# A change to a kernel

A Trainium2 kernel in raw Bass. Each change is traced through the code before it is run; then its result is given, and at the end why.

## The inputs

From the reference program:

~~~python
D_MODEL = 1024
BATCH = 1
SEQ = 512
DEPTH = 2
N_A_LAYERS = DEPTH // 2
N_B_LAYERS = DEPTH - N_A_LAYERS
HEAD_DIM = 64
RWKV_HEADS = D_MODEL // HEAD_DIM
DECAY_LORA = 64
AAA_LORA = 64
GATE_LORA = 160
ATTN_HEADS = D_MODEL // HEAD_DIM
KV_HEADS = 4
GROUP = ATTN_HEADS // KV_HEADS
WINDOW = 128
BLOCK = 128
D_FF = 2816
CONV_WIDTH = 3
RMS_EPS = 1e-6
GN_EPS = 64e-5
NEG_INF = -1e30
CHUNK = 64
Q_BLOCK = 128
N_BUCKETS = 32
MAX_DISTANCE = 128
A_HEADS = 4
A_HEAD_DIM = 64
A_V_DIM = 2 * A_HEAD_DIM
A_WIDTH = A_HEADS * A_V_DIM
B_HEADS = 8
B_HEAD_DIM = 64
B_WIDTH = B_HEADS * B_HEAD_DIM
IDX_HEADS = 8
IDX_DIM = 64
TOPK_MAX = 256
BIAS_HEADS = A_HEADS + B_HEADS
L0_WIDTH = A_WIDTH + B_WIDTH
L0_SIZES = (A_HEADS * 2 * A_HEAD_DIM, A_HEADS * 2 * A_HEAD_DIM, A_WIDTH,
            B_WIDTH, B_HEAD_DIM, B_HEAD_DIM,
            IDX_HEADS * IDX_DIM, IDX_DIM, IDX_HEADS,
            L0_WIDTH)
L0_COLS = sum(L0_SIZES)
C_HEADS = 16
C_NOPE = 64
C_ROPE = 32
C_V = 64
def setup_inputs(seed=0):
    out = dict(first_inputs(seed))
    for name, value in second_inputs(seed + 1).items():
        if name != "x":
            out[name + "_2"] = value
    return out
def setup_inputs(seed=0):
    import zlib
    import numpy as np
    out = dict(_drawn_inputs(seed))
    spreads = {}
    factors = {'w_decay1': 8.0,
     'w_decay2': 8.0,
     'sinks': 8.0,
     'conv_b': 3.357,
     'rel_bias_2': 3.871,
     'e_norm_2': 8.0,
     'e_lam_q1_2': 8.0,
     'e_lam_k1_2': 8.0,
     'e_lam_q2_2': 8.0,
     'e_lam_k2_2': 8.0,
     'e_subln_2': 8.0,
     'o_norm_2': 8.0,
     'o_q_norm_2': 8.0,
     'o_kv_norm_2': 8.0,
     'final_norm_2': 2.829}
    for name, (base, spread) in spreads.items():
        noise = np.random.default_rng([zlib.crc32(name.encode()), seed]).standard_normal(out[name].shape)
        drawn = base * np.exp(spread * noise) if base else spread * noise
        out[name] = __import__('jax').numpy.asarray(drawn.astype(out[name].dtype))
    for name, factor in factors.items():
        out[name] = (out[name] * factor).astype(out[name].dtype)
    return out
~~~

## The kernel

This version passes the check below. Parts that the changes do not touch are left out, as marked.

~~~python
from contextlib import ExitStack
import numpy as np
import concourse.bass as bass
from concourse import mybir
F32 = mybir.dt.float32
ALU = mybir.AluOpType
ACT = mybir.ActivationFunctionType
AX = mybir.AxisListType
P = 128
T = 512
D = 1024
KT = D // P
DFF = 2816
FT = DFF // P
# ... lines 15 to 56 left out
def consts_attn():
# ... lines 58 to 68 left out
    hot = np.zeros((P, 640))
    hot[t5_bucket(rel), np.arange(640)] = 1.0
    return {"ident": np.eye(P), "ones": np.ones((P, P)), "window": window, "late": late, "trig": trig, "hot": hot}
def packed(parts):
    at, n = {}, 0
    for name, a in parts.items():
        at[name] = (n, a.shape[1])
        n += a.shape[1]
    return at, np.concatenate([np.asarray(a, np.float32) for a in parts.values()], 1)
CR_AT, CR = packed(consts_rwkv())
CA_AT, CA = packed(consts_attn())
VEC = {}
_n = 0
for _name, _w in [("norm_g", 64), ("mu", 48), ("w0", 8), ("a0", 8), ("k_k", 8), ("k_a", 8), ("r_k", 8),
                  ("gn_g", 8), ("gn_b", 8), ("kv_g", 8), ("conv", 2 * 2 * FT * 4), ("e_norm", 8),
# ... lines 84 to 92 left out
assert CR_AT["ident"] == CA_AT["ident"] and CR_AT["ones"] == CA_AT["ones"]
# ... lines 94 to 97 left out
PLAIN = 4
SEVENS = FT - PLAIN
# ... lines 100 to 105 left out
    def at(self, turn, name):
        return turn * len(self.names) + (self.index[name] + 1)
# ... lines 108 to 116 left out
    def at(self, turn, name):
        return self.value[turn, name]
# ... lines 119 to 123 left out
    def __init__(self, sem, names, before=0):
        self.sem, self.names, self.before, self.next = sem, names, before, 0
    def at(self, layer, i, s, name):
        n = len(self.names)
        return i * (2 * n) + ((layer * SEVENS + s + self.before) * n + self.names.index(name) + 1)
# ... lines 129 to 132 left out
class Kernel:
    def __init__(self, nc, ctx, ins, out):
        self.nc, self.ins, self.out, self.ctx = nc, ins, out, ctx
        self.arena = ctx.enter_context(nc.sbuf_tensor("arena", [P, ARENA], F32))
        self.ps = ctx.enter_context(nc.psum_tensor("banks", [P, 8, T], F32))
        self.landed = [self.sem(f"slab_landed{s}") for s in range(RING)]
        self.used = [self.sem(f"slab_used{s}") for s in range(RING)]
# ... lines 140 to 145 left out
    def at(self, off, *shape):
        n = int(np.prod(shape))
        assert off + n <= ARENA, (off, shape)
        v = self.arena[:, off:off + n]
        return v if len(shape) == 1 else v.rearrange(
            "p (a b) -> p a b", a=shape[0]) if len(shape) == 2 else v.rearrange(
            "p (a b c) -> p a b c", a=shape[0], b=shape[1])
    def vec(self, name, col=0, n=1):
        return self.arena[:, VEC0 + VEC[name][0] + col:VEC0 + VEC[name][0] + col + n] if isinstance(col, int) \
            else self.arena[:, bass.ds(col + (VEC0 + VEC[name][0]), n)]
    def der(self, col, n=1):
        return self.arena[:, DER0 + col:DER0 + col + n] if isinstance(col, int) \
            else self.arena[:, bass.ds(col + DER0, n)]
    def const(self, at, name):
        o, n = at[name]
        return self.arena[:, CONST0 + o:CONST0 + o + n]
    def begun(self, ins, slot):
        ins.then_inc(self.used[1 - slot], 1)
# ... lines 164 to 187 left out
EARLY_DVE = ["sigmoid", "summed", "k2", "key_max", "key_inverse", "key_r0", "key_r1", "key_r2", "key_r3", "k_grown", "key_unit",
# ... lines 189 to 202 left out
class TimeMix:
    def __init__(self, k):
# ... lines 205 to 224 left out
        at = k.at
# ... lines 226 to 242 left out
        self.ident, self.ones = k.const(CR_AT, "ident"), k.const(CR_AT, "ones")
        self.eye, self.centre = k.const(CR_AT, "eye"), k.const(CR_AT, "centre")
# ... lines 245 to 249 left out
    def start_tensor(self, pe):
        k, ps, V, S = self.k, self.k.ps, self.start_dve, self.start_pe
# ... lines 252 to 256 left out
        for b in range(QB):
            ins = pe.matmul(ps[:, 7, b * P:b * P + P], self.factor[:, b:b + 1].broadcast_to([P, P]), self.ident, start=True,
# ... lines 259 to 275 left out
    def start_scalar(self, act, x_loaded):
# ... lines 277 to 283 left out
        A.done(act.activation(self.factor, k.ps[:, 6, 0:QB], ACT.Sqrt, bias=k.eps, scale=1.0 / D), "root")
    def hidden_scalar(self, act):
        ps, S = self.k.ps, self.start_pe
# ... lines 287 to 290 left out
        ps, S = self.k.ps, self.start_pe
# ... lines 292 to 294 left out
    def start_vector(self, dve, small):
# ... lines 296 to 306 left out
        for name, mix, cols in (("mu_w", 1, slice(0, HD)), ("mu_a", 4, slice(HD, P))):
            mu = k.vec("mu", mix * KT, KT).unsqueeze(2).broadcast_to([P, KT, HD])
# ... lines 309 to 320 left out
        dve.drain().then_inc(k.used[0], 1)
# ... lines 322 to 409 left out
    def token_sums(self, pe, bank, squares):
        heads = self.k.const(CR_AT, "heads")
# ... lines 412 to 415 left out
    def token_spread(self, pe, bank, factors):
        for b in range(QB):
            for h, rows in enumerate(self.HEADS):
                ins = pe.matmul(self.k.ps[rows, bank, b * P:b * P + P],
                                factors[:, 2 * b + h:2 * b + h + 1].broadcast_to([P, HD]), self.ident, start=b == 0,
# ... lines 421 to 428 left out
    def bonus_tensor(self, pe, n):
        pe.wait_ge(self.early_dve.sem, self.early_dve.at(n, "rk"))
        self.side_pe.done(pe.matmul(self.k.ps[:, 3, :], self.k.const(CR_AT, "head_ones"), self.t["RK"], start=True, stop=True),
# ... lines 432 to 445 left out
        ps, S, V, E, A = self.k.ps, self.level_pe, self.level_dve, self.early_dve, self.early_act
# ... lines 447 to 479 left out
        ps, S, V = self.k.ps, self.level_pe, self.level_dve
# ... lines 481 to 505 left out
        ps, S, V = self.k.ps, self.scan_pe, self.scan_dve
# ... lines 507 to 608 left out
    def early_scalar(self, act, n, names):
        k, ps, t = self.k, self.k.ps, self.t
        A, D_, V, S = self.early_act, self.dense_pe, self.early_dve, self.side_pe
# ... lines 612 to 614 left out
        for name in names:
# ... lines 616 to 623 left out
            elif name == "w":
                since(V, n - 1, "sigmoid")
                ins = act.activation(t["TH"], ps[:, 5, :], ACT.Tanh, bias=k.der(n), scale=0.5)
            elif name == "a":
                since(V, n - 1, "b")
                ins = act.activation(t["TA"], ps[:, 6, :], ACT.Tanh, bias=k.der(n + 8), scale=0.5)
            elif name == "blend":
                act.wait_ge(A.sem, A.at(n, "a"))
                since(V, n - 1, "k2")
                ins = act.activation(t["BL"], t["TA"], ACT.Identity, scale=k.der(n + 24), bias=k.der(n + 16))
            elif name == "decayed":
                since(V, n, "summed")
# ... lines 636 to 666 left out
    def y_root_scalar(self, act, n):
        act.wait_ge(self.tail_pe.sem, self.tail_pe.at(n, "var"))
        self.tail_act.done(act.activation(self.y_root, self.k.ps[:, 6, 0:8], ACT.Sqrt, bias=self.k.eps_gn, scale=1.0 / HD),
# ... lines 670 to 699 left out
    def early_vector(self, dve, n, names):
        k, ps, t, A, V, S = self.k, self.k.ps, self.t, self.early_act, self.early_dve, self.side_pe
# ... lines 702 to 710 left out
        for name in names:
# ... lines 712 to 714 left out
            elif name == "summed":
                own("sigmoid")
                since(A, n - 1, "grown")
                ins = dve.tensor_tensor_scan(t["CS"], k.const(CR_AT, "restart"), t["SG"], 0.0, ALU.mult, ALU.add)
# ... lines 719 to 763 left out
    def opening_vector(self, dve, n):
        k, ps, S, V = self.k, self.k.ps, self.level_pe, self.level_dve
        x, z = self.xz[:, :, 0, :, :], self.xz[:, :, 1, :, :]
        every = [P, 2, 4, CH]
        def over(a):
            return a.unsqueeze(1).unsqueeze(1).broadcast_to(every)
# ... lines 770 to 773 left out
        def grams(i, first, bank):
            mask = k.const(CR_AT, "gram_mask")[:, 0:P].unsqueeze(1).broadcast_to([P, 4, P])
# ... lines 776 to 784 left out
        V.done(dve.tensor_tensor(x, in_halves(ps[:, 1, :]), over(k.const(CR_AT, "levels")[:, 0:CH]), ALU.mult), "low")
# ... lines 786 to 793 left out
        for h, (rows, other) in enumerate(self.PLACES):
            first_t = k.const(CR_AT, "first_t")[rows].unsqueeze(1).unsqueeze(1).broadcast_to([HD, 2, 4, CH])
# ... lines 796 to 800 left out
    def levels_vector(self, dve, n, fill):
        k, ps, S, V = self.k, self.k.ps, self.level_pe, self.level_dve
        levels = k.const(CR_AT, "levels")
        for lv in LEVELS:
            mask = levels[:, lv * CH:lv * CH + CH].unsqueeze(1).broadcast_to([P, 4, CH])
# ... lines 806 to 820 left out
        ps, S, V = self.k.ps, self.scan_pe, self.scan_dve
# ... lines 822 to 873 left out
    def vector(self, dve, small):
# ... lines 875 to 877 left out
        in_scan = {0: ["summed"], 1: ["k2"], 4: ["key_max"], 7: ["key_inverse", "key_r0"], 8: ["key_r1", "key_r2"], 9: ["key_r3"],
# ... lines 879 to 895 left out
STREAM = {
    "w_hidden": (2, 0), "w_mix": (PAIRS, 27 * P), "w_o": (4, 16 * P),
    "up0": (FT, 16 * P), "down0": (8, FT * P), "kv": (2, 16 * P), "q": (8, 8 * P), "o_attn": (4, 16 * P),
    "up1": (FT, 16 * P), "down1": (8, FT * P),
    "e_in": (12, 16 * P), "e_diff": (4, 8 * P), "e_sparse": (4, 8 * P), "e_o": (4, 16 * P),
# ... lines 901 to 907 left out
def stream(sp, k, name, first=0, end=None):
    slabs, width = STREAM[name]
    def slab(i, s, source):
        sp.wait_ge(k.used[s], i + TURN[name])
        sp.dma_start(k.ring[s][:, 0:width], source).then_inc(k.landed[s], 16)
    if end is None:
        with sp.Fori(0, slabs // 2) as i:
            for s in range(2):
                slab(i, s, k.ins[name][bass.ds(2 * i + s, 1), :, :].rearrange("a p n -> p (a n)"))
# ... lines 917 to 919 left out
TILES = {"w_o": 4, "o_attn": 4, "e_in": 28, "e_o": 8, "o_in": 24, "o_o": 8}
BASE = {}
_n = 0
for _name, _tiles in TILES.items():
    BASE[_name] = _n
    _n += _tiles
class Linear:
    def __init__(self, k):
        self.k = k
        self.summed, self.copied = k.sem("tile_summed"), k.sem("tile_copied")
    def start(self, act):
        act.drain().then_inc(self.copied, 4)
    def slab(self, pe, name, i, s, source, tiles=2, kt=KT, ready=None):
        k, base = self.k, BASE[name]
        pe.wait_ge(k.landed[s], i * 16 + (TURN[name] + 1) * 16)
        for m in range(tiles):
# ... lines 936 to 944 left out
            ins.then_inc(self.summed, 1)
# ... lines 946 to 952 left out
    def tensor_begun(self, pe, mix):
# ... lines 954 to 956 left out
        for m in range(4):
# ... lines 958 to 963 left out
            ins.then_inc(self.summed, 1)
    def tensor_halves(self, pe, name, source, bridge, n, loaded=None):
        k, base = self.k, BASE[name]
# ... lines 967 to 992 left out
    def free_tensor(self, pe, name, j):
        pe.wait_ge(self.copied, BASE[name] + j + 1)
    def tile_tensor(self, pe, name, j, ring, m, slot, ready=None, fill=None):
# ... lines 996 to 1006 left out
        ins.then_inc(self.summed, 1)
    def tile_scalar(self, act, name, j, dst, function=ACT.Copy):
        act.wait_ge(self.summed, BASE[name] + j + 1)
        return act.activation(dst, self.k.ps[:, j % 4, 0:dst.shape[1]], function).then_inc(self.copied, 1)
    def tensor_after(self, pe, name, bridge, n):
        k, base = self.k, BASE[name]
# ... lines 1013 to 1015 left out
        for t in range(KT):
            bridge.wait_scaled(pe, n, t)
            for m in range(2):
# ... lines 1019 to 1022 left out
                if t == KT - 1:
                    ins.then_inc(self.summed, 1)
        bridge.sum_tensor(pe, n, "2")
        pe.wait_ge(k.landed[1], (TURN[name] + 1) * 16)
        for m in range(2):
# ... lines 1028 to 1035 left out
            ins.then_inc(self.summed, 1)
    def halves_after(self, pe, name, bridge, n, first_bank, summed, slot_begun):
# ... lines 1038 to 1056 left out
        for t in range(KT):
            bridge.wait_half(pe, n, 1, t)
            for m in range(2):
                ins = half_slab(0, 1, m, t)
                if t == KT - 1:
                    ins.then_inc(summed, 1)
        bridge.sum_tensor(pe, n, "2")
        for m in range(2):
# ... lines 1065 to 1070 left out
            ins.then_inc(summed, 1)
    def first_vector(self, dve, name, j, dst, bridge):
        dve.wait_ge(self.summed, BASE[name] + j + 1)
        dve.tensor_tensor(dst, self.k.ps[:, j, :], bridge.keep, ALU.mult).then_inc(self.copied, 1)
class Down:
    ORDER = [1, 0, 3, 2, 5, 4, 7, 6]
    def __init__(self, k, up):
        self.k, self.up = k, up
# ... lines 1079 to 1084 left out
        self.part = {n: k.at(HALF0 + i * T // 2, T // 2) for i, n in enumerate(names[1])}
        self.s = {n: k.at(SD0[n], FT // 2, P) for n in names[2]}
        self.actv = k.at(ACTV, FT, T)
        self.t = {"T1": self.actv[:, 0::2, HI]} | {f"T{i + 2}": up.cross[i] for i in range(3)}
    def raw(self, row, odd):
        return self.k.ring[row][:, 0:FT * P].rearrange("p (t c) -> p t c", t=FT)[:, odd::2, :]
    def tensor(self, pe, layer, bridge, n):
        k, ps, up = self.k, self.k.ps, self.up
        S, A, W, J = self.products, self.parts, self.weights, self.joined
        name, actv = f"down{layer}", self.actv
        gated, crossed = 2 + layer * FT, layer * FT * 2
        last = FT // 2 - 1
        def product(n, bank, w, x, first, waits=None, after=None):
            for t in range(FT // 2):
# ... lines 1099 to 1108 left out
        for q in range(4):
            turn = 4 * layer + q
            one, two = self.raw(0, 0), self.raw(0, 1)
            def even_ready(t):
                if q == 0 and t in (0, last):
                    pe.wait_ge(up.used, gated + FT - (1 if t else 3))
            def odd_ready(t):
                if q == 0 and t in (0, last):
                    pe.wait_ge(up.used, gated + FT - (0 if t else 2))
            def cross_ready(t):
                if q == 0 and t in (0, last):
                    pe.wait_ge(up.crossed, crossed + 2 * FT - (0 if t else 4))
# ... lines 1121 to 1164 left out
        S, A, J = self.products, self.parts, self.joined
# ... lines 1166 to 1193 left out
        k, S, W, turn = self.k, self.products, self.weights, 4 * layer + q
# ... lines 1195 to 1206 left out
        ps, S, A, J, o = self.k.ps, self.products, self.parts, self.joined, bridge.o[n]
# ... lines 1208 to 1225 left out
    def late_vector(self, dve, layer, bridge, n, name):
        ps, S, J, o, turn = self.k.ps, self.products, self.joined, bridge.o[n], 4 * layer + 3
        if name == "P5":
            dve.wait_ge(S.sem, S.at(turn, "P5"))
            J.done(dve.tensor_tensor(o[:, 7, HI], ps[:, 1, LO], self.part["u3"], ALU.add), "c22")
            J.done(dve.tensor_tensor(o[:, 6, HI], ps[:, 1, LO], self.part["u2"], ALU.add), "u4")
        else:
            dve.wait_ge(J.sem, J.at(turn, "u4"))
            dve.wait_ge(S.sem, S.at(turn, "P3"))
            J.done(dve.tensor_tensor(o[:, 6, HI], o[:, 6, HI], ps[:, 2, LO], ALU.add), "c12")
# ... lines 1236 to 1241 left out
def bridge_names():
    pe, act, dve = [], [], []
    for n, (kind, _) in enumerate(BRIDGES):
# ... lines 1245 to 1271 left out
        up = ["h0", "h1", "h2", "u0", "h3", "u1", "h4", "h5", "h6", "h7", "u2", "u3"]
        names_d += [up, ["u0", "u1"] + [f"h{m}" for m in range(KT)], up][n] if n < 3 else [f"h{m}" for m in range(KT)]
# ... lines 1274 to 1277 left out
class Bridge:
    def __init__(self, k, lin, down):
        self.k, self.lin, self.down = k, lin, down
# ... lines 1281 to 1309 left out
    def sum_tensor(self, pe, n, norm):
# ... lines 1311 to 1313 left out
        ones = self.k.const(CR_AT, "ones")
# ... lines 1315 to 1318 left out
    def spread_tensor(self, pe, n, norm):
# ... lines 1320 to 1322 left out
        for i, b in enumerate(blocks):
            ins = pe.matmul(self.k.ps[:, bank, b * P:b * P + P], r[:, i:i + 1].broadcast_to([P, P]),
                            self.k.const(CR_AT, "ident"), start=b == blocks[0], stop=b == blocks[-1])
        self.pe.done(ins, f"{n}.spread{norm}")
    def root_scalar(self, act, n, norm):
        (r, _), b = self.factors(norm), self.blocks(norm)
        act.wait_ge(self.pe.sem, self.pe.at(0, f"{n}.sum{norm}"))
        self.act.done(act.activation(r, self.k.ps[:, self.banks(n, norm)[0], b[0]:b[-1] + 1], ACT.Sqrt, bias=self.k.eps,
# ... lines 1331 to 1352 left out
    def scalar(self, act, n):
        k, lin, D_ = self.k, self.lin, self.dve
        kind, name = BRIDGES[n]
        base = BASE.get(name, 0)
        if kind == "post":
            if n in (1, 3):
                self.down.scalar(act, n // 2, self, n)
            else:
                for m in range(4):
                    act.wait_ge(lin.summed, base + m + 1)
# ... lines 1363 to 1408 left out
    def add_vector(self, dve, n, name, m):
        if name == "a" and n in (1, 3):
            dve.wait_ge(self.down.squared, n // 2 * FULL[n] + m + 1)
        elif name == "a":
            dve.wait_ge(self.lin.copied, 4 + BASE[BRIDGES[n][1]] + m + 1)
# ... lines 1414 to 1438 left out
    def vector(self, dve, n, loaded=None):
        k, lin = self.k, self.lin
        kind, name = BRIDGES[n]
        base = BASE.get(name, 0)
        if kind == "post":
# ... lines 1444 to 1451 left out
            if n in (1, 3):
                self.down.late_vector(dve, n // 2, self, n, "P5")
# ... lines 1454 to 1458 left out
            for m in range(KT + 1):
                self.normed_half_vector(dve, n, 0, m)
                if m and n in (1, 3) and m - 1 == 4:
                    self.down.late_vector(dve, n // 2, self, n, "P3")
# ... lines 1463 to 1471 left out
        else:
            for m in range(KT):
                dve.wait_ge(lin.summed, base + m + 1)
# ... lines 1475 to 1485 left out
class ConvUp:
    def __init__(self, k):
# ... lines 1488 to 1493 left out
        self.part = {n: k.at(HALF0 + i * T // 2, T // 2) for i, n in enumerate(("p1", "p5", "u2", "u3"))}
        self.s = {n: k.at(SUP0 + i * 4 * P, 4, P) for i, n in enumerate(("S1", "S2", "S3", "S4"))}
        self.t = [k.at(O1 + i * 2 * T, 4, T // 2) for i in range(4)]
        self.cross = [k.at(TD0 + i * FT * P, FT // 2, T // 2) for i in range(3)]
        self.actv = k.at(ACTV, FT, T)
        self.row = [k.at(CONV0 + (2 + m) * T, T) for m in range(2)]
        self.summed, self.last_tap, self.taps, self.gelu, self.used = (
            k.sem(n) for n in ("up_summed", "up_last_tap", "up_taps", "up_gelu", "up_gated"))
    def start(self, dve):
        dve.drain().then_inc(self.taps, 8)
        dve.drain().then_inc(self.used, 2)
# ... lines 1505 to 1509 left out
    def slab(self, pe, layer, pair, source, ready=None):
        k, name, base, s = self.k, f"up{layer}", layer * FT, pair % 2
        pe.wait_ge(k.landed[s], (TURN[name] + pair // 2 + 1) * 16)
        for m in range(2):
# ... lines 1514 to 1522 left out
            ins.then_inc(self.summed, 1)
    def tensor(self, pe, layer, bridge, n):
        k, name, base = self.k, f"up{layer}", layer * FT
        pe.wait_ge(self.taps, base * 4 + 8)
        bridge.lin.halves_after(pe, name, bridge, n, UP, self.summed, True)
# ... lines 1528 to 1537 left out
    def seven_tensor(self, pe, layer, i, s, first=False):
        k, ps, S, A, J, W = self.k, self.k.ps, self.products, self.parts, self.joined, self.weights
# ... lines 1540 to 1550 left out
        pe.wait_ge(k.landed[s], i * 16 + (TURN[f"up{layer}"] + PLAIN // 2 + 1) * 16)
        pe.wait_ge(A.sem, A.at(layer, i, s - 2, "c21"))
        if first:
            pe.wait_ge(self.taps, 8 + 4 * (layer * FT + (PLAIN if s else 1)))
# ... lines 1555 to 1574 left out
    def pair_scalar(self, act, layer, i, s, conv, bridge=None, n=0):
        k, base = self.k, layer * FT
        act.wait_ge(self.used, i * 2 + (base + s + 1))
        for m in range(2):
            if bridge:
                act.wait_ge(bridge.dve.sem, bridge.dve.at(0, f"{n}.u{2 * s + m}"))
            else:
                act.wait_ge(self.summed, 2 * PLAIN * layer + 4 * i + 2 * s + m + 1)
            col = i * 8 + (layer * 2 * FT * 4 + m * FT * 4 + 4 * s)
            act.activation(conv[2 * s + m], k.ps[:, self.bank(2 * i + s, m), :], ACT.Identity, scale=k.vec("conv", col + 2),
                           bias=k.vec("conv", col + 3)).then_inc(self.last_tap, 1)
        act.wait_ge(self.taps, i * 8 + (base * 4 + 4 * s + 2 + 8))
        act.activation(conv[2 * s], conv[2 * s], ACT.Gelu_apprx_tanh).then_inc(self.gelu, 1)
    def part_scalar(self, act, layer, i, s, name):
        A, S = self.parts, self.products
        product, bank = {"p1": ("P1", 0), "p5": ("P5", 1), "u2": ("P6", 0), "u3": ("P7", 0), "c21": ("P4", 0)}[name]
        act.wait_ge(S.sem, S.at(layer, i, s, product))
        if name == "c21":
            act.wait_ge(self.used, i * 2 + (2 + layer * FT + PLAIN + s))
        A.done(act.activation(self.row[1][:, LO] if name == "c21" else self.part[name], self.k.ps[:, UP + 2 * (s % 2) + bank, LO],
                              ACT.Copy), name)
    def ident_scalar(self, act, layer, i, s, m, conv):
# ... lines 1597 to 1600 left out
        col = i * 8 + (layer * 2 * FT * 4 + m * FT * 4 + 4 * (PLAIN + s))
        act.activation(conv[m], self.row[m], ACT.Identity, scale=self.k.vec("conv", col + 2),
                       bias=self.k.vec("conv", col + 3)).then_inc(self.last_tap, 1)
    def gelu_scalar(self, act, layer, i, s, conv):
        act.wait_ge(self.taps, i * 8 + (8 + 4 * (layer * FT + PLAIN + s) + 2))
# ... lines 1606 to 1634 left out
    def tap_vector(self, dve, layer, i, j, conv):
        k, base, s, m = self.k, layer * FT, j // 2, j % 2
        dve.wait_ge(self.last_tap, i * 4 + (2 * base + j + 1))
        col = i * 8 + (layer * 2 * FT * 4 + m * FT * 4 + 4 * s)
# ... lines 1639 to 1642 left out
    def gate_vector(self, dve, layer, i, s, conv, out):
        dve.wait_ge(self.gelu, i * 2 + (layer * FT + s + 1))
        o = out[:, i * 2 + s, :] if isinstance(i, int) else flat(out[:, bass.ds(i * 2 + s, 1), :])
        dve.tensor_tensor(o, conv[2 * s], conv[2 * s + 1], ALU.mult).then_inc(self.used, 1)
    def vector(self, dve, layer, conv, out, bridge, n):
        k = self.k
        def rescaled(j):
            dve.wait_ge(self.summed, 2 * PLAIN * layer + j + 1)
# ... lines 1651 to 1673 left out
        with dve.Fori(0, SEVENS // 2 - 1) as i:
# ... lines 1675 to 1677 left out
            self.cross_vector(dve, layer, i + PLAIN // 2)
# ... lines 1679 to 1682 left out
        self.cross_vector(dve, layer, FT // 2 - 1)
    def turned_vector(self, dve, layer, bridge, n):
# ... lines 1685 to 1687 left out
        dve.wait_ge(self.summed, 2 * PLAIN * layer + 4)
# ... lines 1689 to 1695 left out
    def cross_vector(self, dve, layer, q):
        def tile(a, t):
            return flat(a[:, bass.ds(t, 1), :])
        even, odd = tile(self.actv, q * 2), tile(self.actv, q * 2 + 1)
        t2, t3, t4 = (tile(a, q) for a in self.cross)
        count = q * 4 + layer * FT * 2
        dve.wait_ge(self.used, q * 2 + (2 + layer * FT + 2))
# ... lines 1703 to 1708 left out
    def weights_vector(self, dve, layer, i, s, first=False):
        k, S, W = self.k, self.products, self.weights
        a11, a12, a21, a22 = self.raw(s % 2)
        dve.wait_ge(k.landed[s % 2], i * 16 + (TURN[f"up{layer}"] + (PLAIN + s) // 2 + 1) * 16)
# ... lines 1713 to 1720 left out
    def seven_vector(self, dve, layer, i, s, conv):
        ps, S, A, J, p = self.k.ps, self.products, self.parts, self.joined, self.part
# ... lines 1723 to 1729 left out
        base = layer * FT + PLAIN + s
        for m in range(2):
            dve.wait_ge(self.last_tap, i * 4 + (2 * base + m + 1))
            col = i * 8 + (layer * 2 * FT * 4 + m * FT * 4 + 4 * (PLAIN + s))
# ... lines 1734 to 1738 left out
        dve.tensor_tensor(flat(self.actv[:, bass.ds(i * 2 + (PLAIN + s), 1), :]), conv[0], conv[1], ALU.mult).then_inc(self.used, 1)
# ... lines 1740 to 1743 left out
CONV0 = ACTV + FT * T
# ... lines 1745 to 1748 left out
SD0 = {"S1": TD0 + 3 * FT * P, "S2": TD0 + 3 * FT * P + FT * CH, "S3": CONV0, "S4": CONV0 + FT * CH}
assert SD0["S4"] + FT * CH <= HALF0 and SD0["S2"] + FT * CH <= NSQ0
# ... lines 1751 to 1768 left out
EXTRA0 = OSQ0 + 2 * T
assert EXTRA0 + 704 <= ARENA, EXTRA0
# ... lines 1771 to 1782 left out
class Attend:
    def __init__(self, k, name, parts):
# ... lines 1785 to 1787 left out
        self.scored, self.turned, self.summed = (Steps(k.sem(f"{name}_{e}"), ["x"]) for e in ("scored", "turned", "summed"))
# ... lines 1789 to 1791 left out
        self.group, self.final, self.ease, self.add = [], [], [], []
        groups = finals = eases = adds = 0
        for part, n, b in self.couples:
# ... lines 1795 to 1805 left out
        self.ident = k.const(CA_AT, "ident")
    def units(self, c):
        part, g = self.couples[c][0], self.group[c]
# ... lines 1809 to 1814 left out
        part, n, b = self.couples[c]
# ... lines 1816 to 1819 left out
        part, n, b = self.couples[c]
# ... lines 1821 to 1826 left out
        part, n, b = self.couples[c]
# ... lines 1828 to 1847 left out
    def values_tensor(self, pe, c, free):
        part, n, b = self.couples[c]
# ... lines 1850 to 1867 left out
        self.summed.done(ins, "x")
# ... lines 1869 to 1879 left out
    def copied_scalar(self, act, c):
        for g, bank, heads in self.units(c):
            wide = len(heads) * self.weights(c, heads[0]).shape[1]
            act.wait_ge(self.turned.sem, self.turned.at(g, "x"))
            if g >= 4:
                act.wait_ge(self.summed.sem, self.summed.at(self.of_group(g - 4), "x"))
            self.copied.done(act.activation(self.pt[g % 4][:, 0:wide], self.k.ps[:, bank, 0:wide], ACT.Copy), "x")
    def exps_scalar(self, act, c):
        part = self.couples[c][0]
        for w in range(2):
# ... lines 1890 to 1897 left out
            self.exped.done(act.activation(p, raw, ACT.Exp, bias=self.col("max", c, w), scale=-1.0,
# ... lines 1899 to 1907 left out
        part, n, b = self.couples[c]
# ... lines 1909 to 1929 left out
        part = self.couples[c][0]
# ... lines 1931 to 1950 left out
class Queries:
    def __init__(self, k, name, turn, pairs):
        self.k, self.turn, self.pairs = k, turn, pairs
        self.summed, self.copied = Steps(k.sem(f"{name}_queries_summed"), ["x"]), Steps(k.sem(f"{name}_queries_copied"), ["x"])
        self.q = [k.at(QS0 + i * T, T) for i in range(2)]
    AHEAD = 10
    def tensor(self, pe, first, end):
        k = self.k
        for j in range(first, min(end, KT * self.pairs)):
# ... lines 1960 to 1969 left out
            if t == KT - 1:
                self.summed.done(ins, "x")
# ... lines 1972 to 1975 left out
    def scalar(self, act, n, attend):
        act.wait_ge(self.summed.sem, self.summed.at(n, "x"))
# ... lines 1978 to 1983 left out
class Window:
    def __init__(self, k):
# ... lines 1986 to 1989 left out
        window = k.const(CA_AT, "window")
# ... lines 1991 to 2056 left out
        Q.tensor(pe, 0, Q.AHEAD)
        pe.wait_ge(self.kv_act, QB)
        A.tensor(pe, lambda s, n: Q.ready_tensor(pe, n), lambda s: Q.step_tensor(pe, s), free)
    def scalar(self, act):
        Q, A = self.queries, self.attend
        def more(s):
            Q.step_scalar(act, s, A)
            if s % 4 == 1 and s > 4:
                n = s // 4 - 1
                act.wait_ge(A.summed.sem, A.summed.at(4 * n + 3, "x"))
                self.out.done(act.activation(self.k.at(MIX0, KT, T)[:, n, :], self.k.ps[:, 4, :], ACT.Copy), "x")
        Q.scalar(act, 0, A)
        A.scalar(act, more)
    def vector(self, dve):
        dve.tensor_scalar(self.less, self.k.vec("sinks", 0, 16), -1.0, None, ALU.mult).then_inc(self.less_done, 1)
        dve.wait_ge(self.less_done, 1)
        self.attend.vector(dve, lambda s: None, sinks=lambda h: self.less[:, h:h + 1])
class Second:
    def __init__(self, k, lin, bridge):
# ... lines 2076 to 2089 stand in the diff
        self.largest, self.taken = k.sem("largest"), k.sem("taken")
        self.eight = k.at(EXTRA0, 64)
        self.lat_pe = Steps(k.sem("latent_norm_summed"), ["sum", "spread"])
        self.lat_act = Steps(k.sem("latent_norm_squared"), [f"square{t}" for t in range(5)] + ["root"])
        self.lat_dve = Steps(k.sem("latent_norm_inverse"), ["add1", "add2", "add4", "var0", "var1", "inverse", "r0", "r1", "r2", "r3",
                                                           "normed"])
        self.rope_dve = k.sem("rope_turned")
        self.ones, self.ident = k.const(CA_AT, "ones"), k.const(CA_AT, "ident")
        self.queries = Queries(k, "even", TURN["e_diff"], 8)
        self.even = Attend(k, "even", [
            Part("diff", 4, lambda n, w, b: self.queries.q[n % 2][w * HD:w * HD + HD, b * P:b * P + P],
                 lambda n, w, k0, k1: self.kg[w * HD:w * HD + HD, n, k0:k1],
                 lambda n, w, kb: self.va[:, kb, n * P:n * P + P], lambda n, w, b, wide: (self.bias[:, n, T - wide:T], None)),
            Part("sparse", 4, lambda n, w, b: self.queries.q[n % 2][w * HD:w * HD + HD, b * P:b * P + P],
                 lambda n, w, k0, k1: self.kg[w * HD:w * HD + HD, 4, k0:k1], lambda n, w, kb: self.vw[:, kb, 0:HD],
                 lambda n, w, b, wide: (self.bias[:, 2 * n + 4 + w, T - wide:T], self.idx[:, b, 0:wide]))])
        self.oc, self.osq = k.at(OC0, 4, T), k.at(OSQ0, 2, T)
        self.norm_pe = Steps(k.sem("even_norm_summed"), [f"sum{n}" for n in range(4)] + [f"spread{n}" for n in range(4)])
        self.norm_act = Steps(k.sem("even_norm_squared"), [f"{e}{n}" for n in range(4) for e in ("copy", "square")] + ["root"])
# ... lines 2109 to 2112 left out
        late = k.const(CA_AT, "late")
# ... lines 2114 to 2121 left out
    def even_in_tensor(self, pe):
        k, lin, name = self.k, self.lin, "e_in"
        for m in range(4):
            pe.wait_ge(lin.copied, BASE[name] + m + 1)
        lin.halves_after(pe, name, self.bridge, 3, 0, lin.summed, False)
        ring, slot = lin.landed_tensor(pe, name, 2)
        for j in (4, 5):
# ... lines 2129 to 2137 left out
            ins.then_inc(lin.summed, 1)
# ... lines 2139 to 2146 left out
        for j in range(20, 28):
# ... lines 2148 to 2156 left out
            ins.then_inc(lin.summed, 1)
    def between(self, j):
        return {6: (1, 2), 7: (3, 4, 5), 8: (6, 7), 9: (8, 9), 10: (10, 11)}.get(j, ())
    def logits_tensor(self, pe, c):
        k, lin = self.k, self.lin
        n, b = self.index_couples[c]
        pe.wait_ge(lin.copied, 4 + BASE["e_in"] + (3 if n < 2 else 4 + n) + 1)
# ... lines 2164 to 2179 left out
    def even_in_scalar(self, act):
        lin, name = self.lin, "e_in"
        act.wait_ge(lin.copied, 4 + BASE[name] + 4)
        for j in (4, 5):
            act.wait_ge(lin.summed, BASE[name] + j + 1)
# ... lines 2185 to 2197 left out
    def even_in_vector(self, dve):
        lin, bridge, name, V = self.lin, self.bridge, "e_in", self.index_dve
        dve.memset(self.idx[:, 1:QB, :], 0.0)
        dve.tensor_copy(self.idx[:, 0, 0:P], self.k.const(CA_AT, "late")[:, T - P:T])
        bridge.kept(dve, 3)
        lin.first_vector(dve, name, 0, self.kg[:, 5, :], bridge)
        lin.first_vector(dve, name, 1, self.kg[:, 4, :], bridge)
        for m in range(KT):
            bridge.normed_vector(dve, 3, m, bridge.keep)
        for j in (2, 3):
            lin.first_vector(dve, name, j, self.oc[:, j - 2, :], bridge)
        dve.wait_ge(lin.copied, 4 + BASE[name] + 6)
        for c, (n, b) in enumerate(self.index_couples):
            for w in range(2):
                dve.wait_ge(self.index_act.sem, self.index_act.at(2 * c + w, "x"))
                if w or n:
                    dve.wait_ge(V.sem, V.at(2 * c if w else 2 * (c - 3) + 1, "x"))
                idx = self.idx[:, b, 0:(b + 1) * P]
# ... lines 2216 to 2223 stand in the diff
        k = self.k
        rb, hot = k.vec("rel_bias", 0, 12), k.const(CA_AT, "hot")
        pe.matmul(k.ps[0:12, 6, :], rb[0:32], hot[0:32, 0:T], start=True, stop=True)
        pe.matmul(k.ps[0:12, 7, 0:P], rb[0:32], hot[0:32, T:640], start=True, stop=True).then_inc(self.setup_pe, 1)
        pe.wait_ge(self.setup_dve, 1)
        pe.matmul(k.ps[:, 5, 0:2], self.ones, k.der(44, 2), start=True, stop=True).then_inc(self.setup_pe, 1)
    def setup_scalar(self, act):
        k = self.k
        act.wait_ge(self.setup_pe, 1)
        act.activation(self.line[0:12, 0:T], k.ps[0:12, 6, :], ACT.Copy)
        act.activation(self.line[0:12, T:640], k.ps[0:12, 7, 0:P], ACT.Copy)
# ... lines 2235 to 2248 stand in the diff
        dve.tensor_scalar(k.der(43), k.vec("subln"), 1.0 - LAM_INIT, None, ALU.mult)
        dve.wait_ge(self.setup_act, 2)
        dve.tensor_tensor(k.der(42), k.der(41), k.der(40), ALU.subtract).then_inc(self.setup_dve, 1)
        dve.wait_ge(self.setup_dve, 2)
# ... lines 2253 to 2259 stand in the diff
        steps = [(i, b) for i in range(TOPK // 8) for b in range(1, QB)]
        if part == 0:
            for b in range(1, QB):
                dve.memset(self.idx[0:CH, b, b * P + CH:(b + 1) * P], MASKED)
            dve.drain().then_inc(self.taken, 1)
        for j in range(part * (len(steps) + 1) // parts, (part + 1) * (len(steps) + 1) // parts):
            if j < len(steps):
                i, b = steps[j]
                dve.wait_ge(self.taken, max(1, j - 1))
                dve.max(self.eight[:, 8 * b:8 * b + 8], self.idx[:, b, 0:(b + 1) * P]).then_inc(self.largest, 1)
            if j:
                i, b = steps[j - 1]
                wide = self.idx[:, b, 0:(b + 1) * P]
                dve.wait_ge(self.largest, j)
                dve.match_replace(wide, self.eight[:, 8 * b:8 * b + 8], wide, TAKEN).then_inc(self.taken, 1)
        if part == parts - 1:
            dve.wait_ge(self.taken, len(steps) + 1)
            for b in range(1, QB):
                wide = self.idx[:, b, 0:(b + 1) * P]
                dve.tensor_scalar(wide, wide, 0.5 * TAKEN, MASKED, ALU.is_gt, ALU.mult)
    def even_tensor(self, pe):
# ... lines 2281 to 2287 left out
        def more(s):
# ... lines 2289 to 2296 left out
            if s % 2 == 0 and 0 <= n < 4:
                pe.wait_ge(self.norm_dve.sem, self.norm_dve.at(0, f"normed{n - 1}" if n else "r3"))
                r = self.factors()[0]
                for b in range(QB):
                    ins = pe.matmul(k.ps[:, 5, b * P:b * P + P], r[:, n * QB + b:n * QB + b + 1].broadcast_to([P, P]),
# ... lines 2302 to 2305 left out
        pe.wait_ge(self.lin.copied, 4 + BASE["e_in"] + 28)
# ... lines 2307 to 2309 left out
    def even_scalar(self, act):
        k, Q, A = self.k, self.queries, self.even
        def more(s):
            Q.step_scalar(act, s, A)
            n = s // 4 - 1
            if s % 4 == 1 and 0 <= n < 4:
                act.wait_ge(A.summed.sem, A.summed.at(4 * n + 3, "x"))
# ... lines 2317 to 2320 left out
            if s == 20:
                act.wait_ge(self.norm_pe.sem, self.norm_pe.at(0, "sum3"))
                self.norm_act.done(act.activation(self.factors()[0], k.ps[:, 5, 0:16], ACT.Sqrt, bias=k.eps, scale=1.0 / P), "root")
        Q.scalar(act, 0, A)
        A.scalar(act, more)
    def even_vector(self, dve):
# ... lines 2327 to 2332 left out
        def more(s):
            if s < 32 - self.EARLY:
                self.choose_vector(dve, self.EARLY + s, 32)
            pair = s // 4 - 1
            if s % 4 == 1 and pair >= 4:
                dve.wait_ge(A.summed.sem, A.summed.at(4 * pair + 3, "x"))
# ... lines 2339 to 2354 left out
    def odd_in_tensor(self, pe):
        k, lin, name = self.k, self.lin, "o_in"
# ... lines 2357 to 2368 left out
        for j in range(14, 22):
# ... lines 2370 to 2376 left out
            ins.then_inc(lin.summed, 1 if j < 21 else 3)
# ... lines 2378 to 2385 left out
    def latent_spread_tensor(self, pe):
# ... lines 2387 to 2389 left out
        for i in range(2):
            for b in range(QB):
                ins = pe.matmul(k.ps[:, 6 + i, b * P:b * P + P], r[:, i * QB + b:i * QB + b + 1].broadcast_to([P, P]), self.ident,
                                start=True, stop=True)
        self.lat_pe.done(ins, "spread")
    def odd_in_scalar(self, act):
        k, lin, name = self.k, self.lin, "o_in"
        act.wait_ge(lin.copied, 4 + BASE[name] + 4)
        for t in range(4):
            self.lat_act.done(act.activation(self.oc[:, t, :], self.kg[:, t, :], ACT.Square), f"square{t}")
        for j in range(4, 14):
            if j == 4:
                act.wait_ge(lin.summed, BASE[name] + j + 1)
                self.lat_act.done(act.activation(self.osq[:, 0, :], k.ps[:, 0, :], ACT.Square), "square4")
            lin.tile_scalar(act, name, j, self.kg[:, j, :], ACT.Copy if j < 6 else ACT.Silu)
            if j == 7:
                r, _ = self.factors()
                act.wait_ge(self.lat_pe.sem, self.lat_pe.at(0, "sum"))
                act.activation(r[:, 0:QB], k.ps[:, 6, 0:QB], ACT.Sqrt, bias=k.eps, scale=1.0 / (3 * P))
                self.lat_act.done(act.activation(r[:, QB:2 * QB], k.ps[:, 6, QB:2 * QB], ACT.Sqrt, bias=k.eps, scale=0.5 / P), "root")
# ... lines 2410 to 2413 left out
    def odd_in_vector(self, dve):
        k, lin, bridge, name, V = self.k, self.lin, self.bridge, "o_in", self.lat_dve
# ... lines 2416 to 2431 left out
        dve.wait_ge(lin.copied, 4 + BASE[name] + 6)
# ... lines 2433 to 2449 left out
    def rope_vector(self, dve):
        k = self.k
        rows, other = slice(HD, HD + 32), slice(HD + 32, P)
        trig = k.const(CA_AT, "trig")
# ... lines 2454 to 2460 left out
        k, S = self.k, self.odd_pe
# ... lines 2462 to 2483 left out
    def latent_tensor(self, pe):
# ... lines 2485 to 2498 left out
        pe.wait_ge(self.lin.copied, 4 + BASE["o_in"] + 24)
# ... lines 2500 to 2504 left out
        k, S = self.k, self.odd_pe
# ... lines 2506 to 2521 left out
    def pair_vector(self, dve, n, what):
# ... lines 2523 to 2526 left out
        self.odd_dve.done(dve.tensor_tensor(self.qt[n % 2 * 2 + w][half], self.k.ps[half, 6 + w, :],
                                            self.k.const(CA_AT, "trig")[half], ALU.mult), what)
    def latent_vector(self, dve):
        A = self.odd
        def more(s):
# ... lines 2532 to 2535 left out
            if s % 4 == 1 and n >= 0:
                dve.wait_ge(A.summed.sem, A.summed.at(4 * n + 3, "x"))
# ... lines 2538 to 2542 left out
        lin, bridge = self.lin, self.bridge
# ... lines 2544 to 2577 left out
def program(nc, ins, out):
    with ExitStack() as ctx:
        k = Kernel(nc, ctx, ins, out)
        mix, lin, up, win = TimeMix(k), Linear(k), ConvUp(k), Window(k)
        down = Down(k, up)
# ... lines 2583 to 2588 left out
        sec = Second(k, lin, bridge)
        actv = k.at(ACTV, FT, T)
# ... lines 2591 to 2615 left out
        def _(pe):
# ... lines 2617 to 2619 left out
            up.tensor(pe, 0, bridge, 0)
# ... lines 2621 to 2623 left out
            sec.setup_tensor(pe)
            lin.tensor(pe, "o_attn", k.at(MIX0, KT, T), 1, lambda t: pe.wait_ge(win.out.sem, win.out.at(t, "x")))
            lin.tensor_halves(pe, "o_attn", k.at(MIX0, KT, T), bridge, 2)
            up.tensor(pe, 1, bridge, 2)
            down.tensor(pe, 1, bridge, 3)
            sec.tensor(pe)
        @block.scalar
        def _(act):
            lin.start(act)
            act.wait_ge(zeroed, 1)
            mix.scalar(act, x_loaded)
            bridge.scalar(act, 0)
            up.scalar(act, 0, conv, bridge, 0)
            bridge.scalar(act, 1)
            win.kv_scalar(act, bridge)
            win.scalar(act)
            sec.setup_scalar(act)
            bridge.scalar(act, 2)
            up.scalar(act, 1, conv, bridge, 2)
# ... lines 2643 to 2653 stand in the diff
            dve.memset(k.eps, RMS_EPS)
            dve.memset(k.eps_gn, GN_EPS)
            dve.drain().then_inc(zeroed, 1)
            mix.vector(dve, small)
            bridge.vector(dve, 0, lambda: dve.wait_ge(xin, 16))
            up.vector(dve, 0, conv, actv, bridge, 0)
            bridge.vector(dve, 1)
            win.kv_vector(dve, bridge)
            win.vector(dve)
# ... lines 2663 to 2669 stand in the diff
def blocks(w, cols=None):
    w = np.asarray(w) if cols is None else np.asarray(w)[:, cols]
    return w.reshape(w.shape[0] // P, P, w.shape[1]).transpose(1, 0, 2).reshape(P, -1)
def beside(w, left, width):
    out = np.zeros((w.shape[0], width), w.dtype)
    out[:, left:left + w.shape[1]] = w
    return out
def rows_padded(w):
    out = np.zeros((P, w.shape[1]), w.dtype)
    out[:w.shape[0]] = w
    return out
def laid_out(i):
    i = {n: np.asarray(a) for n, a in i.items()}
    f = {}
    f["x"] = np.ascontiguousarray(i["x"][0].T.reshape(KT, P, T).transpose(1, 0, 2))
    conv = np.concatenate([i["conv_w"], i["conv_b"][:, None]], 1)
    conv = conv.reshape(2, 4, 2 * FT, P).transpose(3, 0, 2, 1).reshape(P, -1)
    vec = {"norm_g": columns(i["norm_g"]), "mu": columns(i["mu"]), "w0": columns(i["w_decay0"]),
# ... lines 2688 to 2691 left out
           "sinks": np.broadcast_to(i["sinks"].reshape(1, -1), (P, 16)),
# ... lines 2693 to 2711 left out
    for l in range(2):
        up = i["w_up"][l]
        f[f"up{l}"] = np.stack([np.concatenate([blocks(up, slice(j * P, j * P + P)),
                                                blocks(up, slice(DFF + j * P, DFF + j * P + P))], 1) for j in range(FT)])
# ... lines 2716 to 2722 left out
    f["e_in"] = np.concatenate([tiles(np.concatenate([ki, ki, kb, kb, qi[:, 0:256]], 1), 2), vw[None],
# ... lines 2724 to 2741 left out
def kernel(**inputs):
# ... lines 2743 to 2746 left out
    handles = {n: nc.dram_tensor(n, a.shape, mybir.dt.from_np(a.dtype), kind="ExternalInput").ap() for n, a in arrays.items()}
    out = nc.dram_tensor("out", (P, KT, T), F32, kind="ExternalOutput").ap()
# ... lines 2749 to 2752 left out
~~~

## The check

Each version is built for the chip and then run in the instruction-level simulator with its race detector on. The run must end, and the outputs must be finite and agree with the reference within bounds. A version can fail by a data race, a semaphore race, a deadlock, NaN or inf, wrong values, a read of memory that it has not written, or a refusal by the build. The simulator fills memory that was never written with NaN and refuses most reads of bytes that still belong to an earlier tile. The race detector takes semaphore waits and drains, with what follows from them, as order. Queue order serves between TensorE's matmuls and transposes, except in the row-tile case below; on another engine it does not order a compute instruction's write after an earlier compute instruction's read, whatever the distance. It also counts as data races, when nothing orders them, two engines on one PSUM bank and 32-partition quadrant, reads included; two matmuls from different row tiles of one tiling mode into one bank and quadrant; and two Pool instructions in which different Q7 cores both read or both write the same 16 partitions, the cores being counted from each operand's start partition. A wait on an engine's compute instruction covers its earlier compute instructions. Most reads of SBUF or PSUM bytes last written under another tensor's name are refused, padding included.

## Change 1, to the kernel above

~~~diff
--- before.py
+++ after.py
@@ -2076,14 +2076,14 @@
         self.k, self.lin, self.bridge = k, lin, bridge
         self.setup_pe, self.setup_act, self.setup_dve = (k.sem(f"setup_{n}") for n in ("pe", "act", "dve"))
         self.scratch_stored, self.bias_loaded = k.sem("scratch_stored"), k.sem("bias_loaded")
-        self.scratch = k.nc.dram_tensor("bias_scratch", [12, P * 641], F32)
+        self.scratch = k.nc.dram_tensor("bias_scratch", [12, self.COPIES * 641], F32)
         self.kg, self.va, self.vw = k.at(KG0, 14, T), k.at(VA0, QB, T), k.at(VW0, QB, 72)
         self.bias, self.idx = k.at(BIAS0, 12, T), k.at(IDX0, QB, T)
         self.mix = k.at(MIX0, KT, T)
         self.o2 = k.at(PB0, KT, T)
         self.vl = k.at(VL0, QB, D)
         self.rot = [k.at(ROT0 + i * T, T) for i in range(2)]
-        self.line = k.at(EXTRA0 + 64, 640)
+        self.line = k.const(CA_AT, "hot")
         self.lam = k.der(42)
         self.index_pe, self.index_act, self.index_dve = (Steps(k.sem(f"index_{e}"), ["x"]) for e in ("pe", "act", "dve"))
         self.index_couples = [(n, b) for n in range(4) for b in range(1, QB)]
@@ -2216,8 +2216,9 @@
                 V.done(dve.scalar_tensor_tensor(idx, self.relu(c, w), self.vw[:, b, HD + 2 * n + w:HD + 2 * n + w + 1], idx,
                                                 ALU.mult, ALU.add), "x")
         dve.wait_ge(V.sem, V.at(23, "x"))
-        self.late_vector(dve)
         for part in range(self.EARLY):
+            if part == self.EARLY - 4:
+                self.late_vector(dve)
             self.choose_vector(dve, part, 32)
     EARLY = 26
     def setup_tensor(self, pe):
@@ -2235,14 +2236,15 @@
         act.drain().then_inc(self.setup_act, 1)
         act.wait_ge(self.setup_pe, 2)
         act.activation(k.der(40, 2), k.ps[:, 5, 0:2], ACT.Exp).then_inc(self.setup_act, 1)
-    def bias_out(self, pool, part):
+    COPIES = 16
+    def bias_out(self, pool):
         pool.wait_ge(self.setup_act, 1)
-        pool.dma_start(bass.AP(self.scratch.ap().tensor, 3 * part * P * 641, [[P * 641, 3], [641, P], [1, 640]]),
-                      self.line[3 * part:3 * part + 3, :].unsqueeze(1).broadcast_to([3, P, 640])).then_inc(self.scratch_stored, 16)
-    def bias_in(self, pool):
-        pool.wait_ge(self.scratch_stored, 64)
-        pool.dma_start(self.bias, bass.AP(self.scratch.ap().tensor, 127, [[640, P], [P * 641, 12], [1, T]])
-                      ).then_inc(self.bias_loaded, 16)
+        pool.dma_start(bass.AP(self.scratch.ap().tensor, 0, [[self.COPIES * 641, 12], [641, self.COPIES], [1, 640]]),
+                       self.line[0:12, :].unsqueeze(1).broadcast_to([12, self.COPIES, 640])).then_inc(self.scratch_stored, 16)
+    def bias_in(self, pool, part):
+        n = self.COPIES
+        pool.dma_start(self.bias[part * n:part * n + n], bass.AP(self.scratch.ap().tensor, P - 1 - part * n,
+                                                                 [[640, n], [n * 641, 12], [1, T]])).then_inc(self.bias_loaded, 16)
     def setup_vector(self, dve):
         k = self.k
         dve.tensor_tensor(k.der(44, 2), k.vec("lam", 0, 2), k.vec("lam", 2, 2), ALU.mult).then_inc(self.setup_dve, 1)
@@ -2253,7 +2255,7 @@
         dve.tensor_scalar(k.der(42), k.der(42), -LAM_INIT, None, ALU.add)
     def late_vector(self, dve):
         k = self.k
-        dve.wait_ge(self.bias_loaded, 16)
+        dve.wait_ge(self.bias_loaded, P // self.COPIES * 16)
         last = self.bias[:, :, T - P:T]
         dve.tensor_tensor(last, last, k.const(CA_AT, "late")[:, T - P:T].unsqueeze(1).broadcast_to([P, 12, P]), ALU.add)
     def choose_vector(self, dve, part, parts):
@@ -2643,11 +2645,13 @@
             sec.scalar(act)
         @block.gpsimd
         def _(pool):
-            for part in range(4):
-                pool.wait_ge(up.used, 2 + FT + PLAIN * (part + 1))
-                sec.bias_out(pool, part)
+            pool.wait_ge(up.used, 2 + 2 * FT)
+            sec.bias_out(pool)
+            pool.wait_ge(sec.scratch_stored, 16)
             pool.wait_ge(bridge.act.sem, bridge.act.at(0, "3.keep"))
-            sec.bias_in(pool)
+            for part in range(P // sec.COPIES):
+                pool.wait_ge(lin.summed, BASE["e_in"] + 5 + part)
+                sec.bias_in(pool, part)
         @block.vector
         def _(dve):
             up.start(dve)
@@ -2663,7 +2667,6 @@
             sec.setup_vector(dve)
             bridge.vector(dve, 2)
             up.vector(dve, 1, conv, actv, bridge, 2)
-            dve.wait_ge(sec.scratch_stored, 64)
             sec.vector(dve)
 def columns(a):
     return np.asarray(a).reshape(-1, P).T
~~~

### Trace

1. The diff, in order.
 - `self.scratch` shrinks from [12, 128*641] to [12, 16*641] in DRAM.
 - `self.line` moves from `EXTRA0 + 64` to the constant `hot` (640 columns).
 - `late_vector` moves from before the `choose_vector` loop to just before part 22 (`EARLY - 4`).
 - `bias_out` becomes one DMA of 12 heads x 16 copies, adding 16 to `scratch_stored`.
 - `bias_in` becomes one of eight DMAs, each filling 16 partitions of `bias` and adding 16 to `bias_loaded`.
 - `late_vector` waits for 128 instead of 16.
 - The Pool program waits for `up.used` 46, `scratch_stored` 16, `3.keep`, then `lin.summed` `BASE["e_in"] + 5 + part`.
 - The Vector wait `scratch_stored, 64` is removed.

2. Addresses of the scratch write. The destination is `[[10256, 12], [641, 16], [1, 640]]` from 0. Head h, copy r, column c lands at h*10256 + r*641 + c, and the largest is 11*10256 + 15*641 + 639 = 123070, inside 12*10256 = 123072. The source is `line[0:12]` broadcast to [12, 16, 640], so the counts match. The source repeats elements, which the Trainium skill's DMA page allows; the destination names each element once.

3. Addresses of the scratch read. For part q and row r the start is 127 - 16q + 640r = 641r + (127 - (16q + r)). That is copy r, column 127 - p with p = 16q + r.
 - The old form was 127 + 640p = 641p + (127 - p): the same column of an identical copy.
 - Part 0, row 0: columns 127..638. Part 3, row 5 (p = 53): columns 74..585. Part 7, row 15 (p = 127): offset 15 + 9600 = 9615 = 15*641, columns 0..511.
 - Column 640 of a copy is never written. Is it read? The largest column is 638 and the smallest 0, so no. The highest address is 11*10256 + 127 + 9600 + 511 = 123054, in bounds.
 - The destination `self.bias[16q:16q+16]` is [16, 12, 512], the source shape. Partitions step only through dim 0. All 128 partitions are covered once.

4. Who owns `hot` when `line` is written? `setup_tensor` reads `hot[0:32, 0:T]`, then `hot[0:32, T:640]`, and the second matmul carries `.then_inc(self.setup_pe, 1)`. Matmuls complete in program order on TensorE, so the increment covers both reads. `setup_scalar` does `act.wait_ge(self.setup_pe, 1)` before both `act.activation(self.line[0:12, ...])` writes. The load of the constants precedes the matmul that reads them, and the Scalar write follows that matmul, so write after write is ordered as well. The third setup matmul reads `self.ones` and `k.der(44, 2)`, not `hot`. No other printed line reads `hot`. The two activations together fill all 640 columns of rows 0..11, exactly the DMA's source. `line` keeps its shape [P, 640] and dtype F32.

5. Does the DMA see those writes? `act.drain().then_inc(self.setup_act, 1)` follows both, and `bias_out` waits for `setup_act` 1. The later increment to 2 is on the same engine after a wait, so level 1 means the drain. Closed.

6. Is anything lost with `dve.wait_ge(sec.scratch_stored, 64)`? It kept Vector work of the second half from running ahead of the DMA's read of the old `line` at `EXTRA0 + 64`. The source now lies in `hot`. `self.eight` occupies `EXTRA0` to `EXTRA0 + 63`, away from it. Printed Vector uses of CA constants, `late` and `trig`, are reads of other columns. No printed write enters `hot` after setup, so the DMA's read has no opponent. Buffers at left-out offsets near the constants cannot be checked.

7. The Pool wait `up.used` at 2 + 44 = 46: can it be reached? `up.start` adds 2; `gate_vector` and `seven_vector` add one per tile, 22 per layer, giving 2 + 44 = 46. `Down.odd_ready` for layer 1 waits for `gated + FT` = 24 + 22 = 46 too. It is reached before any bias is needed.

8. DRAM order: Pool waits for `scratch_stored` 16, which only one DMA increments, before any `bias_in`. The full 16 means landed, as the skill's DMA page says. That page also warns about two in-flight DMAs sharing a semaphore. Eight share `bias_loaded`, but the printed wait is for 8*16 = 128, the total, so no partial count can satisfy it. Their destinations are disjoint partitions and their overlapping DRAM accesses are reads only.

9. Is `bias` free when the loads start? The `3.keep` wait remains, and the new `lin.summed` waits only delay them. BASE: w_o 0, o_attn 4, e_in 8. Part 0 waits for 13 (tile 4 summed), part 3 for 16, part 7 for 20 (tile 11). All `lin.summed` increments come from TensorE, in order, and `e_in` takes it to 36. The thresholds are met by unique levels.

10. Can it deadlock? Vector reaches `late_vector` only after `V.at(23)` and choose parts 0..21, and there waits for `bias_loaded` 128, hence for tile 11. Tile 11 needs slabs, `lin.copied` from the Scalar side, and the logits of `between(6..10)`; the index sums those feed on are done by Vector before its first `choose_vector`. Nothing printed in tiles 0..11 needs a choice or `late_vector`. The previous position of the wait was earlier still in Vector's order, so the new one adds no edge from the tiles to Vector; the Pool-to-TensorE edge is met by work independent of `bias`. No cycle appears.

11. The moved `late_vector` had the drain of part 0 behind it, covering its write to `bias` before the attention reads. What covers it now? There are 97 turns if `TOPK` is 256 (96 steps). Part 22 begins at j = 22*97//32 = 66. The `match_replace` at j = 66, issued after `late_vector`, raises `taken` to 67 (the drain gives 1, turn 1 gives 2). At j = 68 Vector waits for `taken` 67, and that wait covers earlier Vector instructions. Part 25 ends at j = 77, so the cover comes inside `even_in_vector`, before `even_vector`. A smaller `TOPK` is possible in principle; at 64 the turns are 25, part 22 starts at j = 17 and part 25 ends at 19: `match_replace` at 17 gives 18 and the wait at 19 is for 18, still covered.

12. Does `late_vector` disturb the choosing pipeline? It touches only `bias` and `late`; `idx` and `eight` keep their `taken` and `largest` waits. The first `memset` of `idx` in `choose_vector` still follows the wait for `V.at(23)`. Index 22 lies in range(26), so it runs exactly once.

13. Legality: `COPIES` is a class attribute, so `self.COPIES` in `__init__` resolves. The DMAs have 192 runs of 2560 B or 2048 B each, fewer than the former 1536 in one DMA, and stay F32 without cast. Pool touches no PSUM.

14. Weighing. The addresses reproduce the old table, counts match, and every moved access has a wait. The riskiest new access is the Scalar write of `line` over `hot`, closed by `act.wait_ge(self.setup_pe, 1)`; next is the later `late_vector` write, closed by `dve.wait_ge(self.taken, max(1, j - 1))`. What remains is left-out lines that might write near `hot` or wait on `bias_loaded`. The forecast is that the version passes.

Verdict before the run: it passes the check (chance of passing: 88 in 100).

### Result

The version passed the check. It also gave the right result on a Trainium2 chip.

## Why change 1 passed

A near version failed with a data race:

~~~text
RaceCondition: Single-core race (core 0)
READ(arena) without proper synchronization with prior op WRITE(arena) which is DVE instruction #2006, but this READ is only synchronized with DVE instructions through #2002.
Prior Instruction I-15812 : DVE TensorTensor wait:S[bias_loaded]>=128 out=[dt.float32@arena_set+38494:[[52992, 128], [512, 12], [1, 128]]] in=[dt.float32@arena_set+38494:[[52992, 128], [512, 12], [1, 128]], dt.float32@arena_set+16000:[[52992, 128], [0, 12], [1, 128]]] op=AluOpType.add 
[cut]
~~~

From that version to this one:

~~~diff
--- before.py
+++ after.py
@@ -2218,6 +2218,7 @@
         dve.wait_ge(V.sem, V.at(23, "x"))
         for part in range(self.EARLY):
+            if part == self.EARLY - 4:
+                self.late_vector(dve)
             self.choose_vector(dve, part, 32)
-        self.late_vector(dve)
     EARLY = 26
     def setup_tensor(self, pe):
~~~

The delicate place is the write to `last` in `late_vector`, which moved from before the first `choose_vector` into the loop. It has no increment of its own. Before the change, part 0's `dve.drain()` stood behind it.

The cover is now in the waits of `choose_vector`. The first is `dve.wait_ge(self.largest, j)` in turn 34, which waits for the `max` of turn 33, issued after the write; `dve.wait_ge(self.taken, max(1, j - 1))` follows one turn later. With 49 turns (`TOPK` 128), part 22 starts at turn 33. The `match_replace` there, issued after the write, raises `taken` to 34, and turn 35 waits for 34. By the check's rule, a wait on an engine's compute instruction covers its earlier compute instructions. Part 25 ends at turn 38, so the write is ordered before `even_vector` starts.

In the near version `self.late_vector(dve)` came after the loop. Turn 38's last wait, `largest` 38, reaches only the `max` of turn 37. Counting back from the blamed write #2006 over the two instructions of turn 38 and the `match_replace` of turn 37 gives that `max` as #2002, exactly where the message stops. The reader is cut off; likely it is the Vector engine's first use of `self.bias` in the attention. The Trainium skill's VectorE page says too that the DRAIN after each op does not make a same-engine read after a write safe.

The trace in hindsight. The forecast was right. Step 11 decided it: it asked what replaces part 0's drain and counted, for a `TOPK` of 256, `taken` 67 at turn 66, the wait at turn 68 and the last turn 77, all of which recount correctly for that value; here `TOPK` is 128. Step 11 took `TOPK` as 256 conditionally and also closed 64; the near message's #2002 and #2006 fit the order of instructions in the turns, whatever that value. Step 6 left open the buffers near `hot`, and step 10 described tiles 0 to 11 of `e_in` from largely left-out lines; the pass settles both for the simulator. Step 14 ranked the `line` write over `hot` as riskier than the late write, while the near version broke at the latter. The chip run also gave the right result.

To carry over. When a Vector write without its own increment moves past a drain, count the semaphore values of the instructions after it and find a wait, before the first reader, on a compute instruction issued later than the write.
